# A change to a kernel

A Trainium2 kernel in raw Bass. Each change is traced through the code before it is run; then its result is given, and at the end why.

## The inputs

From the reference program:

~~~python
D_MODEL = 1024
BATCH = 1
SEQ = 256
DEPTH = 1
GRID_W = 64
CTX_LEN = 256
ATT_HEADS = 8
ATT_KV_HEADS = 2
ATT_GROUP = ATT_HEADS // ATT_KV_HEADS
ATT_HEAD_DIM = 64
ATT_WIDTH = ATT_HEADS * ATT_HEAD_DIM
ATT_KV_WIDTH = ATT_KV_HEADS * ATT_HEAD_DIM
WINDOW = 128
BLOCK = 128
ROPE_BASE = 10000.0
HG_WIDTH = D_MODEL // 2
HG_EXPAND = 128
HG_HEADS = HG_WIDTH // HG_EXPAND
CHUNK = 64
D_FF = 2816
N_MOD = 9
IN_WIDTH = ATT_WIDTH + 2 * ATT_KV_WIDTH + 5 * HG_WIDTH + 2 * D_MODEL
EPS = 1e-6
NEG_INF = -1e30
DEPTH_2 = 2
Q_BLOCK = 128
NEG_INF_2 = -1e30
LN_EPS = 1e-5
RMS_EPS = 1e-6
MLA_HEADS = 4
MLA_Q_RANK = 256
MLA_KV_RANK = 128
MLA_NOPE = 64
MLA_ROPE = 32
MLA_V = 64
ROPE_THETA = 10000.0
SB_HEADS = 4
SB_DIM = 64
SW_Q_HEADS = 8
SW_KV_HEADS = 2
SW_DIM = 64
SW_WINDOW = 128
DF_HEADS = 4
DF_DIM = 32
DF_VDIM = 2 * DF_DIM
A_WIDTH = MLA_HEADS * MLA_V
B_WIDTH = SB_HEADS * SB_DIM
C_WIDTH = SW_Q_HEADS * SW_DIM
D_WIDTH = DF_HEADS * DF_VDIM
N_BRANCH = 4
N_EXPERTS = 32
TOP_K = 2
def setup_inputs(seed=0):
    out = dict(first_inputs(seed))
    for name, value in second_inputs(seed + 1).items():
        if name != "x":
            out[name + "_2"] = value
    return out
def setup_inputs(seed=0):
    import zlib
    import numpy as np
    out = dict(_drawn_inputs(seed))
    spreads = {}
    factors = {'norm_pre': 3.391,
     'norm_post': 3.667,
     'attn_sink': 8.0,
     'hgrn_lb_fwd': 4.74,
     'hgrn_lb_bwd': 3.657,
     'hgrn_norm': 4.477,
     'mla_q_norm_2': 8.0,
     'mla_kv_norm_2': 8.0,
     'sw_sinks_2': 7.076,
     'df_lq1_2': 5.989,
     'df_lk1_2': 4.456,
     'df_lq2_2': 8.0,
     'df_lk2_2': 8.0,
     'df_subln_2': 8.0,
     'b_gate_2': 8.0,
     'ln1_b_2': 2.895,
     'ln2_b_2': 3.519}
    for name, (base, spread) in spreads.items():
        noise = np.random.default_rng([zlib.crc32(name.encode()), seed]).standard_normal(out[name].shape)
        drawn = base * np.exp(spread * noise) if base else spread * noise
        out[name] = __import__('jax').numpy.asarray(drawn.astype(out[name].dtype))
    for name, factor in factors.items():
        out[name] = (out[name] * factor).astype(out[name].dtype)
    return out
~~~

## The kernel

This version passes the check below. Parts that the changes do not touch are left out, as marked.

~~~python
import itertools
from collections import namedtuple
from contextlib import ExitStack
import concourse.bass as bass
import numpy as np
from concourse import mybir
P = 128
D = 1024
KD = D // P
T = 256
D_FF = 2816
FT = D_FF // P
EPS = 1e-6
LN_EPS = 1e-5
BANK = 512
HEADS, HD = 8, 64
HG_HEADS = 4
WINDOW = 128
GRID_W = 64
IN1 = dict(aq=0, ak=512, hq=768, hff=1280, hfb=1792, hi=2304, hg=2816, ga=3328, gh=4352)
LEVELS = [64, 32, 16, 8, 4, 2, 1]
NEG = -1e30
LAYERS = 2
ALPHA = (2 * LAYERS) ** 0.25
EXPERTS, GROUPS, PER_GROUP, D_EXPERT = 32, 8, 4, 256
SLOTS_AT = (0, 256, 384, 512, 576, 640, 704, 768)
N_SLOTS = 800
PLACE_COLS = N_SLOTS + 5 * P
# ... lines 29 to 34 stand in the diff
BRANCH_TILES = (2, 2, 4, 2)
HALF = 2048
DENSE = [("c", 0, 4 * 416), ("c", 1, 4 * 416), ("sbqk", 0, HALF), ("sbqk", 1, HALF), ("v", 0, 4 * 384), ("v", 1, 4 * 384),
         ("swq", 0, HALF), ("swq", 1, HALF), ("swk", 0, HALF), ("dfv", 0, HALF), ("dfqk", 0, HALF), ("dfqk", 1, HALF)]
DENSE += [("gate", i, HALF) for i in range(16)]
DENSE += [("br", i, n * D) for i, n in enumerate(BRANCH_TILES)]
DENSE += [("out", i, HALF) for i in range(4)]
N_DENSE = len(DENSE)
DENSE_AT = {(what, i): n for n, (what, i, _) in enumerate(DENSE)}
N_SPLIT = N_DENSE - len(BRANCH_TILES)
DENSE_WIDTH = sum(w for _, _, w in DENSE)
C_Q, C_KV, C_ROPE = 256, 128, 32
TWO_PI_PARTS = (6.28125, 0.0019350051879882812, 3.019916050561733e-07)
ROUND = 1.5 * 2.0 ** 23
COLS = {}
_at = 0
for _name, _n in (("c", 8), ("c_ctx", 8), ("b_ada", 72), ("norm_pre", 24), ("lb_f0", 4), ("lb_f1", 4),
                  ("lb_b0", 4), ("lb_b1", 4), ("hgrn_norm", 4), ("halves", 2), ("quarters", 4),
                  ("rev8", 8), ("tri", 16), ("iota8", 8), ("firsts", 8), ("slots_at", 8), ("tri8", 64), ("layers", 136)):
    COLS[_name] = (_at, _n)
    _at += _n
N_COLS = _at
PER_LAYER_COLS = 68
class Jobs:
    def __init__(self, used):
        self.used = list(used)
    def take(self, *banks):
        jobs = []
        for b in banks:
            jobs.append((b, self.used[b]))
            self.used[b] += 1
        return jobs
class Units:
    SLOTS = 4
    def __init__(self):
        self.dmas = []
    def add(self, n, dmas=1):
        first = len(self.dmas)
        self.dmas += [dmas] * n
        return first
    def loaded(self, u):
        return 16 * sum(self.dmas[v] for v in range(u % self.SLOTS, u + 1, self.SLOTS))
FF_HALVES = FT + FT // 2
EARLY_ADA = 4
def early_units():
    order = [("ada", 0, u) for u in range(EARLY_ADA)]
    ada = EARLY_ADA
    for i in range(11):
        order.append(("in", 1, i))
        for _ in range(2):
            if ada < 18:
                order.append(("ada", 0, ada))
                ada += 1
    order += [("out", 1, i) for i in range(6)]
    order += [("mix", 0, i) for i in range(11)] + [("woa", 0, 0), ("woh", 0, 0), ("wout", 0, 0), ("wout", 0, 1)]
    for what, n in (("in", 11), ("out", 6)):
        order += [(what, 2, i) for i in range(n)]
    return order
MIX = ["hq", "hff", "hi", "ak", "aq", "hfb", "hg", "ga", "ga2", "gh", "gh2"]
def unit_width(unit):
    what, _, i = unit
    return 2048 if (what, i) == ("out", 5) or (what, i) == ("mix", 3) else 4096
FOUR_BEHIND = ((1, 1), (1, 3), (2, 0), (2, 1))
Hidden = namedtuple("Hidden", "rank step station size ins outs first last")
def expert_order():
    units, hidden = [], []
    def add(*unit):
        units.append(unit)
        return len(units) - 1
    def whole(rank, e):
        ins, outs = (add("in", rank, e, 0),), (add("out", rank, e, 0),)
        for station in ((0, 1) if rank == 0 else (rank + 1,)):
            hidden.append(Hidden(rank, e, station, P, ins, outs, e == 0, e == PER_GROUP - 1))
    def pair(rank, j):
        ins, outs = tuple(add("in", rank, j, part) for part in range(2)), (add("out", rank, j, 0),)
        hidden.append(Hidden(rank, j, rank + 1, 64, ins, outs, j == 0, j == 1))
    def four(rank, ins, outs):
        hidden.append(Hidden(rank, 0, rank + 1, 32, tuple(ins), tuple(outs), True, True))
    def one(rank, e, u_in, u_out):
        hidden.append(Hidden(rank, e, rank + 1, P, (u_in,), (u_out,), e == 0, e == PER_GROUP - 1))
# ... lines 115 to 119 left out
    for rank in (1, 2):
        for e in range(PER_GROUP):
            u_in = add("in", rank, e, 0)
            if (rank, e) == (2, 2):
                four(7, ins, [add("out", 7, 0, part) for part in range(2)])
            if (rank, e) in FOUR_BEHIND:
                parts[len(hidden)] = len(ins)
                ins.append(add("in", 7, 0, len(ins)))
            one(rank, e, u_in, add("out", rank, e, 0))
# ... lines 129 to 173 left out
def build_program(nc, io, stop=None):
# ... lines 175 to 188 left out
    with ExitStack() as ctx:
        def sb(name, shape, dt=fp32):
            return ctx.enter_context(nc.sbuf_tensor(name, shape, dt))
        def sem(name):
            return ctx.enter_context(nc.semaphore(name))
# ... lines 194 to 197 left out
        with ExitStack() as raw:
            raw.enter_context(nc.sbuf_tensor("below_x_hi", [P, 4 * 4096 + 4 * D], fp32))
# ... lines 200 to 279 left out
        with ExitStack() as raw:
            TOKENS = raw.enter_context(nc.sbuf_tensor("TOKENS", [P, KD, N_SLOTS], fp32))
        TOKENS_LO = sb("TOKENS_LO", [P, KD, N_SLOTS], fp32r)
# ... lines 283 to 290 left out
        TOK_HI = sb("TOK_HI", [P, KD, T], fp32r)
# ... lines 292 to 526 left out
                J_OX.append(jobs.take(6)[0])
            if n == 0:
                J_G2 += jobs.take(2)
                J_SM.append(jobs.take(0, 1))
            elif n < 5:
                J_G2 += jobs.take(0)
                J_SM.append(jobs.take(1, 2, 3, 0))
            else:
                J_BR0 += jobs.take(0)
                J_BR1 = jobs.take(1, 2, 3, 7)
            J_PB.append(jobs.take(*[4 + i % 2 for i in range(4 if kind == "sw" else 2)]))
            J_OV.append(jobs.take(6)[0])
        J_BR2 = jobs.take(0, 4, 5, 1)
        J_OX.append(jobs.take(6)[0])
        J_BR = [J_BR0, J_BR1, J_BR2, jobs.take(2, 3, 7, 0)]
        J_OUT2 = jobs.take(4, 5, 1, 6)
        J_XT2 = jobs.take(2, 3, 7, 0)
        J_ROUTE = jobs.take(3)
        J_ROUTE2 = jobs.take(2)
        J_PLACE = jobs.take(3)
        J_GATHER = [jobs.take(4 + k % 4)[0] for k in range(KD)]
        J_GATES = jobs.take(1)[0]
        J_GATHER2 = [jobs.take(4 + k % 4)[0] for k in range(KD)]
        J_PT2 = [jobs.take(6 + i % 2)[0] for i in range(5)]
        MOE_UNITS, HIDDEN, FOUR_PARTS = expert_order()
        N_UNITS, N_HIDDEN = len(MOE_UNITS), len(HIDDEN)
        SLOT_UNITS = [len(range(s, N_UNITS, RING2)) for s in range(RING2)]
        FOUR = next(n for n, h in enumerate(HIDDEN) if h.size == 32)
        FOUR_AT = min(FOUR_PARTS)
        DOWN_BANKS = ((2, 3), (4, 5), (2, 3), (6, 7), (6, 7), (6, 7), (6, 7), (6, 7), (4, 5))
        J_UP, J_TURN, J_DOWN, J_SCATTER = [], [], {}, {}
        SCATTERS, DOWN_DONE = [], []
        waiting = []
        for n in range(N_HIDDEN + 1):
            if n == FOUR_AT:
                J_UP_FOUR = jobs.take(4)[0]
            if n < N_HIDDEN:
                J_UP.append(J_UP_FOUR if n == FOUR else jobs.take(n % 2)[0])
            steps, done = [], None
            if n:
                J_TURN.append(jobs.take((n - 1) % 2)[0])
                h = HIDDEN[n - 1]
                if h.first:
                    J_DOWN[h.station] = jobs.take(*DOWN_BANKS[h.station])
                steps, waiting = waiting, []
                if h.last:
                    done = h.station
                    waiting = [(done, t, half) for t in range(2) for half in range(2)]
            for station, t, half in steps:
                J_SCATTER[station, t, half] = jobs.take(DOWN_BANKS[station][half])[0]
            SCATTERS.append(steps)
            DOWN_DONE.append(done)
        LAST_SCATTER = waiting
        for station, t, half in LAST_SCATTER:
            J_SCATTER[station, t, half] = jobs.take(DOWN_BANKS[station][half])[0]
        J_XT3 = jobs.take(0, 1, 2, 3)
        up_uses, out_uses = {}, {}
        for n, h in enumerate(HIDDEN):
            for u in h.ins:
                up_uses[u] = n
            for u in h.outs:
                out_uses[u] = n
        FREED, free_counts = [], [0] * RING2
        for u in range(N_UNITS):
            n = up_uses.get(u, out_uses.get(u))
            if u in up_uses and u == HIDDEN[n].ins[-1]:
                FREED.append(("full", J_UP[n]))
            elif u in out_uses and HIDDEN[n].last:
                FREED.append(("full", J_DOWN[HIDDEN[n].station][1]))
# ... lines 596 to 602 stand in the diff
        for r in SPLIT_RANKS:
            first = next(n for n in EXPERT_STARTS if HIDDEN[n].rank == r)
            TOKENS_AT.setdefault(1 if r == 0 else next(n for n in EXPERT_STARTS if HIDDEN[n].rank == 1) - 2, []).append(r)
        BEFORE_TANH, AFTER_TANH = [[] for _ in HIDDEN], [[] for _ in HIDDEN]
        for x, n in enumerate(EXPERT_STARTS):
            AFTER_TANH[n - 1] = [(x, "in", q) for q in range(4)] + AFTER_TANH[n - 1]
            (BEFORE_TANH[FOUR] if n == FOUR - 1 else AFTER_TANH[n]).extend((x, "out", q) for q in range(4))
        PIECE_NUMBER = {}
        for n in range(N_HIDDEN):
            for piece in BEFORE_TANH[n] + AFTER_TANH[n]:
                PIECE_NUMBER[piece] = len(PIECE_NUMBER)
        N_PIECES, N_SPLIT_STEPS = len(PIECE_NUMBER), sum(SPLIT_STEP)
        EXPERT_OF = {n: x for x, (a, b) in enumerate(zip(EXPERT_STARTS, EXPERT_ENDS)) for n in range(a, b + 1)}
        LAYER_USES = [n - m for n, m in zip(jobs.used, before_layers)]
        def at(L, job):
            bank, use = job
            return bank, L * LAYER_USES[bank] + use
        def loaded(eng, u):
            eng.wait_ge(slot_loaded[u % 4], units.loaded(u))
            return ring[:, u % 4, :]
        def frees(u):
            return EARLY[u][0] not in SPLIT or u in LAST_FOUR
        def frees_until(u):
            return sum(frees(v) for v in range(u % 4, u + 1, 4))
        def released(eng, u):
            if u >= 4:
                what, n, i = EARLY[u - 4]
                if frees(u - 4):
                    eng.wait_ge(slot_free[u % 4], frees_until(u - 4))
                else:
                    eng.wait_ge(*HALF_DONE[n][2 * i + 1 if what == "in" else min(FT + 2 * i + 1, FF_HALVES - 1)])
            return ring[:, u % 4, :]
        def release(u):
            nc.tensor.drain().then_inc(slot_free[u % 4], 1)
        def half_of(n, h):
            u = UNIT["in", n, h // 2] if h < FT else UNIT["out", n, (h - FT) // 2]
            return u, slice(h % 2 * 2048, h % 2 * 2048 + 2048)
        def halves_before(n, h):
            return (n - 1) * FF_HALVES + h
        def hid_hi(f):
            return HID_HI[:, f % 4, :] if f % 4 < 2 else HT_HI[:, f % 4 - 2, :]
        def dense_unit(L, what, i=0):
            return U_LAYERS + L * N_DENSE + DENSE_AT[what, i]
        def split_number(L, n):
            return L * N_SPLIT + (n if n < DENSE_AT["br", 0] else n - len(BRANCH_TILES))
        MOE_SLOTS = [(U_LAYERS + N_DENSE + s) % 4 for s in range(4)]
        freed_so_far = [frees_until(U_LAYERS - 4 + (s - U_LAYERS) % 4) for s in range(4)]
        DENSE_DONE, MOE_DONE = {}, {}
        def next_free(s):
            freed_so_far[s] += 1
            return slot_free[s], freed_so_far[s]
        def last_of(L, job):
            bank, use = at(L, job)
            return bank_full[bank], use + 1
        for L in range(LAYERS):
            for n, (what, i, _) in enumerate(DENSE):
                job = None
                if what == "c":
                    job = J_C[1]
                elif what == "v":
                    job = J_VTOK[1] if i else None
                elif what == "out":
                    job = (None, J_OUT2[1], J_OUT2[3], J_OUT2[3])[i]
                elif what == "br":
                    job = J_BR[i][3]
                else:
                    job = dict(sbqk=J_SBQK, swq=J_SWQ, swk=J_SWK, dfv=J_DFV, dfqk=J_DFQK, gate=J_G2)[what][i]
                DENSE_DONE[L, n] = last_of(L, job) if job else next_free(dense_unit(L, what, i) % 4)
# ... lines 671 to 740 left out
        SBQT = region(14592, 2, T)
        SBKZ = region(15104, 4, T)
        SWQT = region(16128, 4, T)
        SWKZ = region(17152, 4, T)
        DFQT = region(18176, 2, T)
        DFKZ = region(18688, 8, T)
        LCOLS = region(20736, 36)
        LN_COLS = region(20896, 4, KD)
        HBIAS = region(20800, 32)
        SINK2 = region(20864, 8)
        SUBG = region(20880, 1)
        NEG_LAM = region(20884, 1)
        SPARE = X[:, 2:4, :].rearrange("p t n -> p (t n)")
        POS_ROW_I = SPARE[:, 0:T].bitcast(i32)
        POS_ROW = SPARE[:, T:2 * T]
        POS_ROW_GAP = SPARE[:, 2 * T:4 * T].rearrange("p (t n) -> p t n", t=2)
        LAMS = SPARE[:, 1024:1280].rearrange("p (i l n) -> p i l n", i=4, l=LAYERS)
        angle = SPARE[:, 1280:1344].rearrange("p (t a n) -> p t a n", t=2, a=2)
        turns = SPARE[:, 1344:1408].rearrange("p (t a n) -> p t a n", t=2, a=2)
        PB = [X[:, 2:4, :].rearrange("p t (a n) -> p (t a) n", n=T), HT[:, :, T:2 * T]]
        SB_E, SB_L = PB
        MERGED2 = region(11264, KD, T)
        MERGED2_LO, MERGED2_HI = [HT_HI[:, :, :].rearrange("p k n -> p (k n)")[:, i * HALF:(i + 1) * HALF]
                                  .rearrange("p (k n) -> p k n", k=KD) for i in range(2)]
        HIDG = region(0, 2, T)
        HIDT = region(512, T)
        ROUTE = region(1024, 64)
        LOGITS = region(2816, T)
        BIASED = region(1152, 16, 4)
        PAIR = region(1280, 16, 8)
        GROUP = region(1408, 16)
        GMAX = region(1440, 8)
        PICK = region(1472, 16)
        CMP = region(1536, 16, 4, 4)
        CMP2 = region(1792, 16, 4, 4)
        RANK = region(2048, 16, 4)
        GW = region(2176, 2, EXPERTS + PER_GROUP)
        SLOT = region(2304, 2)
        COUNT = region(2320, GROUPS)
        BEHIND = region(2336, 2, GROUPS)
        RANKG = region(2352, GROUPS)
        FIRST = region(2360, GROUPS)
        STARTS = region(2368, GROUPS)
        IS_RANK = region(2432, GROUPS, GROUPS)
        IS_RANK2 = region(2496, GROUPS, GROUPS)
        MORE = region(2560, GROUPS, GROUPS)
        MORE2 = region(2624, GROUPS, GROUPS)
        GATES = region(2688, STATIONS, PER_GROUP)
        GATES2 = region(2728, 4, 2, 2)
        GATE_OF = region(2744, 4, 2)
        GATES4 = region(2752, PER_GROUP)
        GATE_OF4 = region(2756, 1)
        SOFT = [("mla", 0), ("mla", 1), ("sw", 0), ("sw", 1), ("df", 0), ("df", 1)]
        MAPS = dict(mla=4, sw=8, df=8)
        OUT_HEADS = dict(mla=4, sw=8, df=4)
        SCALE = dict(mla=MLA_DIM ** -0.5, sw=HD ** -0.5, df=32.0 ** -0.5)
        BRANCH = dict(mla=0, sb=1, sw=2, df=3)
        def gate_part(i):
            return X[:, 2 + i // 2, i % 2 * BANK:i % 2 * BANK + BANK].rearrange("p (a n) -> p a n", a=2)
        def piece_parts(piece):
            x, what, q = piece
            h = HIDDEN[EXPERT_STARTS[x]]
            s = (h.ins if what == "in" else h.outs)[0] % RING2
            if what == "in":
                cut = slice(q * D, (q + 1) * D)
                return RING[s][:, cut], IN_HI[q], RING_LO[s][:, cut]
            cut = slice(q % 2 * D + q // 2 * BANK, q % 2 * D + q // 2 * BANK + BANK)
            return by_two(RING[s][:, cut]), OUT_HI[q], by_two(RING_LO[s][:, cut])
# ... lines 809 to 815 stand in the diff
            how, until = FREED[u]
            if how == "free":
                eng.wait_ge(moe_free[u % RING2], L * free_counts[u % RING2] + until)
            else:
                eng.wait_ge(bank_full[until[0]], at(L, until)[1] + 1)
        def probs_before(n):
            return sum(OUT_HEADS[kind] // 2 for kind, _ in SOFT[:n])
        def maps_before(n):
            return sum(MAPS[kind] for kind, _ in SOFT[:n])
        N_MAPS, N_PAIRS = maps_before(6), probs_before(6)
        @block.sync
        def _(sp):
            def load(u, dst, src, g=0):
                sp.dma_start(dst, src).then_inc(slot_loaded[u % 4], 16)
            at_row = [0]
            for unit in EARLY:
                at_row.append(at_row[-1] + P * unit_width(unit))
            def early(first, n):
                for u in range(first, first + n):
                    width = unit_width(EARLY[u])
                    v = released(sp, u)[:, 0:width]
                    load(u, v, io["early"][at_row[u]:at_row[u + 1]].rearrange("(p n) -> p n", p=P))
            def const(dst, src):
                sp.dma_start(dst, src).then_inc(late_loaded, 16)
            sp.dma_start(X[:, 0:2, :], io["x"].rearrange("(t p) n -> p t n", p=P)).then_inc(tokens_loaded, 16)
            sp.dma_start(X[:, 2:4, :], io["ctx"].rearrange("(t p) n -> p t n", p=P)).then_inc(tokens_loaded, 16)
            early(0, EARLY_ADA + 1)
            for g, j in enumerate((2, 2, 5, 8)):
                const(G[:, g, :], io["b_ada"][j * D:(j + 1) * D].partition_broadcast(P))
            const(MASK_F, io["pair_masks"])
            const(reset[:, :], io["reset"])
            const(window[:, :, :], io["window"])
            const(rope1[:, :, :, :], io["rope"].rearrange("p t (a n) -> p t a n", a=2))
            const(sink1[:, :], io["attn_sink"].partition_broadcast(P))
            const(later[:, :], io["later"])
            const(w_router[:, :, :], io["w_router"].rearrange("(k p) n -> p k n", p=P))
            const(router_bias[:, :], io["router_bias"].partition_broadcast(P))
            const(inv_freq[:, :], io["inv_freq"])
            const(lam_init[:, :], io["lam_init"])
            for l in range(LAYERS):
                const(sink2[:, l, :], io["sw_sinks"][l, :].partition_broadcast(P))
            const(pos_i[:, :], io["pos_cols"])
            first = EARLY_ADA + 1
            early(first, UNIT["out", 1, 4] - first)
            sp.wait_ge(*HALF_DONE[1][FT - 1])
            for n in range(3):
                sp.dma_start(NORM_POST[:, n, :], io["norm_post"][n, :].partition_broadcast(P)).then_inc(norm_post_loaded, 16)
            first = UNIT["out", 1, 4]
            early(first, U_LAYERS - first)
            for L in range(LAYERS):
                def dense(first, n):
                    for i in range(first, first + n):
                        u, width = U_LAYERS + L * N_DENSE + i, DENSE[i][2]
                        if i >= 4:
                            sp.wait_ge(*DENSE_DONE[L, i - 4])
                        elif L:
                            sp.wait_ge(*MOE_DONE[L - 1, u % 4])
                        else:
                            sp.wait_ge(slot_free[u % 4], frees_until(u - 4))
                        at_row = P * (L * DENSE_WIDTH + sum(w for _, _, w in DENSE[:i]))
                        load(u, ring[:, u % 4, 0:width], io["l_dense"][at_row:at_row + P * width].rearrange("(p n) -> p n", p=P))
                dense(0, DENSE_AT["br", 0])
                sp.wait_ge(layer_start, L + 1)
                dense(DENSE_AT["br", 0], N_DENSE - DENSE_AT["br", 0])
                sp.wait_ge(x_ready, 8)
                sp.wait_ge(order_ready, L + 1)
                firsts = {}
                for u, (what, rank, step, part) in enumerate(MOE_UNITS):
                    if rank not in firsts:
                        firsts[rank] = sp.value_load(order_of[0:1, rank:rank + 1], min_val=0, max_val=EXPERTS - PER_GROUP)
# ... lines 886 to 896 left out
                    if rank < 3:
                        e, count, width = step, 1, KD * BANK if what == "in" else 2 * D
                    elif rank < 7:
                        e, count, width = 2 * step, 2, 4 * BANK if what == "in" else 2 * D
# ... lines 901 to 905 left out
                    row = L * (EXPERTS * P) + firsts[rank] * P + e * P
# ... lines 907 to 914 left out
        def _(se):
# ... lines 916 to 1010 left out
            def key_decay(d, i):
                tile = TILES[d][i]
                cut = slice(tile * P, tile * P + P)
# ... lines 1014 to 1025 left out
            def query_decay(d):
# ... lines 1027 to 1029 left out
                else:
                    for h in range(HG_HEADS):
                        for tile in range(2):
                            cut = slice(tile * P, tile * P + P)
# ... lines 1034 to 1132 left out
            for L in range(LAYERS):
# ... lines 1134 to 1258 left out
                for t, i in ((0, 0), (0, 1), (1, 1)):
                    job = J_XT2[2 * t + i]
                    filled(se, at(L, job))
                    for k in range(4 * i, 4 * i + 4):
                        last = act(TOKENS[:, k, t * P:t * P + P], PS[job[0]][:, k % 4 * P:(k % 4 + 1) * P], ACT.Identity,
# ... lines 1264 to 1270 left out
                for k in range(1, KD, 2):
                    scaled(TOKENS[:, k, 0:BANK], J_GATHER[k], k, BANK)
                def beside(n):
                    if n == 0:
                        for k in range(1, KD, 2):
                            scaled(TOKENS[:, k, BANK:], J_GATHER2[k], k, N_SLOTS - BANK)
# ... lines 1277 to 1284 left out
                def round_piece(piece):
                    x, what, q = piece
                    h = HIDDEN[EXPERT_STARTS[x]]
                    unit_loaded(se, L, (h.ins if what == "in" else h.outs)[0])
                    if x:
                        last_use = EXPERT_ENDS[x - 1]
                        if what == "out":
                            unit_freed(se, L, HIDDEN[last_use].outs[0])
                        elif q < 2:
                            se.wait_ge(up_half_done, L * N_SPLIT_STEPS + sum(SPLIT_STEP[:last_use + 1]))
# ... lines 1295 to 1298 left out
                for n in range(N_HIDDEN + 1):
                    if n and SPLIT_STEP[n - 1]:
# ... lines 1301 to 1403 left out
        def _(ve):
# ... lines 1405 to 1520 left out
            def post(ev, t, J, g, buf, count):
                tiles = len(J) // 2
                for half in range(2):
                    cut = slice(half * BANK, half * BANK + BANK)
# ... lines 1525 to 1726 left out
            for b in range(2):
# ... lines 1728 to 1734 left out
                cut = slice(b * 8, b * 8 + 8)
# ... lines 1736 to 1828 left out
            for i in range(4):
                t, k = i // 2, 4 * (i % 2)
                ve.wait_ge(x_hi_ready, i + 1)
                own = slice(t * P, t * P + P)
                tt(HT_LO[:, k:k + 4, own], cat(J_XT[i], 4, P), X_HI[:, k:k + 4, own], ALU.subtract).then_inc(*free(J_XT[i]))
# ... lines 1834 to 1836 left out
            for L in range(LAYERS):
# ... lines 1838 to 2097 left out
                for half in range(2):
                    cut = slice(half * BANK, half * BANK + BANK)
# ... lines 2100 to 2109 left out
                for k in range(4):
                    last = ts(TOKENS[:, k, P:2 * P], PS[job[0]][:, k * P:(k + 1) * P], LN_COLS[:, 0, k:k + 1],
# ... lines 2112 to 2151 left out
                def expert_weights():
# ... lines 2153 to 2165 left out
                    rank = RANK.rearrange("p (t g) e -> p t (g e)", t=2)
                    nc.vector.reduce_sum(GMAX[:, 4:6], rank, X_AXIS)
# ... lines 2168 to 2170 left out
                    for t in range(2):
                        ts(GW[:, t, 0:EXPERTS], rank[:, t, :], GMAX[:, 4 + t:5 + t], 0.5, ALU.mult, ALU.mult)
                    ve.drain()
                    own = GW[:, :, 0:EXPERTS].rearrange("p t (g e) -> p t e g", e=PER_GROUP)
                    nc.vector.reduce_sum(GW[:, :, EXPERTS:], own, X_AXIS)
# ... lines 2176 to 2208 left out
                for c in (slice(0, BANK), slice(BANK, PLACE_COLS)):
# ... lines 2210 to 2215 left out
                for k in range(0, KD, 2):
                    scaled(TOKENS[:, k, 0:BANK], J_GATHER[k], k, BANK)
# ... lines 2218 to 2233 left out
                def add(station, t, half):
                    cut = slice(half * BANK, half * BANK + BANK)
# ... lines 2236 to 2238 left out
                def subtract_tokens(r):
                    ve.wait_ge(tokens_rounded, L * len(SPLIT_RANKS) + SPLIT_RANKS.index(r) + 1)
# ... lines 2241 to 2246 left out
                for n in range(N_HIDDEN + 1):
                    if n and SPLIT_STEP[n - 1]:
                        ve.wait_ge(hidt_rounded, L * N_SPLIT_STEPS + sum(SPLIT_STEP[:n]))
                        tt(HIDT_PARTS[:, 1, :], PS[J_TURN[n - 1][0]][:, 0:T], HIDT_PARTS[:, 0, :],
                           ALU.subtract).then_inc(*free(J_TURN[n - 1]))
                    if n < N_HIDDEN:
                        for piece in BEFORE_TANH[n]:
                            subtract_piece(piece)
                        h, ps = HIDDEN[n], PS[J_UP[n][0]]
                        if h.size == P:
                            by = GATES[:, h.station, h.step:h.step + 1]
                        elif h.size == 64:
                            by = GATE_OF[:, h.rank - 3, h.step:h.step + 1]
# ... lines 2260 to 2266 left out
                    if n == 0:
                        for k in range(0, KD, 2):
                            scaled(TOKENS[:, k, BANK:], J_GATHER2[k], k, N_SLOTS - BANK)
                    for r in TOKENS_AT.get(n, ()):
                        subtract_tokens(r)
                    for step in SCATTERS[n][:2]:
                        add(*step)
# ... lines 2274 to 2276 left out
                    for step in SCATTERS[n][2:]:
                        add(*step)
# ... lines 2279 to 2283 left out
                    if DOWN_DONE[n] is not None:
                        for half in range(2):
                            job = J_DOWN[DOWN_DONE[n]][half]
                            ve.wait_ge(down_rounded, L * (2 * STATIONS) + 2 * FINISHED.index(DOWN_DONE[n]) + half + 1)
                            cut = slice(half * BANK, half * BANK + BANK)
# ... lines 2289 to 2296 left out
                def residual(layer, own=range(2)):
                    ve.wait_ge(rows2_loaded, layer * 32 + 32)
                    for t in own:
# ... lines 2300 to 2312 left out
        def _(pe):
# ... lines 2314 to 2389 left out
            def ffn_out(n, J, tiles, after=lambda m, done: None):
# ... lines 2391 to 2396 left out
                for m, some in steps:
# ... lines 2398 to 2401 left out
                    for t in some:
                        own = slice(t * P, t * P + P)
                        for a in range(2):
                            f = 2 * m + a
                            for half in range(2):
                                job, to = J[half * tiles + t], slice(half * BANK, half * BANK + BANK)
                                last = three(PS[job[0]][:, :], hid_hi(f)[:, own], HID_LO[:, f, own], w_hi[:, a, to], w_lo[:, a, to],
# ... lines 2409 to 2497 left out
            def pair_scores(J, k_of, q_of):
                for tile in range(2):
                    ps = acquire(pe, J[tile])
                    for h in range(HG_HEADS):
                        cut = slice(tile * P, tile * P + P)
# ... lines 2503 to 2543 left out
            for t in range(2):
                ps = acquire(pe, J_O[t])
                cut = slice(t * P, t * P + P)
# ... lines 2547 to 2637 left out
            for L in range(LAYERS):
# ... lines 2639 to 2666 left out
                def features(job, what, i):
                    w_hi, w_lo = split_unit(what, i, KD, 256)
                    ps = take(job)
                    for a in range(2):
                        cut = slice(a * P, a * P + P)
# ... lines 2672 to 2675 left out
                def tokens_half(outs, what, i, width, x_hi, x_lo, jobs=None, ready=None):
                    w_hi, w_lo = split_unit(what, i, 4, width)
                    for t in range(2):
                        own = slice(t * P, t * P + P)
                        for k in range(4):
# ... lines 2681 to 2683 left out
                            last = three(outs[t], x_hi[:, kk, own], x_lo[:, kk, own], w_hi[:, k, :], w_lo[:, k, :],
# ... lines 2685 to 2691 left out
                for k, t in [(k, t) for t in range(2) for k in range(KD)] if L == 0 else [(k, t) for k in range(KD) for t in range(2)]:
# ... lines 2693 to 2695 left out
                    own, (w_hi, w_lo) = slice(t * P, t * P + P), halves[k // 4]
                    last = three(outs[t], X_HI[:, k, own], HT_LO[:, k, own], w_hi[:, k % 4, :], w_lo[:, k % 4, :],
# ... lines 2698 to 2730 left out
                for t in range(2):
                    own = slice(t * P, t * P + P)
                    for k in range(KD):
                        last = three(ps[:, t * T:(t + 1) * T], X_HI[:, k, own], HT_LO[:, k, own], w_hi[:, k, :], w_lo[:, k, :],
# ... lines 2735 to 2788 left out
                def scores(n):
                    kind, b = SOFT[n]
                    cut = slice(b * P, b * P + P)
# ... lines 2792 to 2808 left out
                def outputs(n):
                    kind, b = SOFT[n]
                    side, heads = n % 2, OUT_HEADS[kind]
                    step = 2 if kind == "df" else 1
                    def to_keys(i):
# ... lines 2814 to 2818 left out
                        for a in range(2):
                            for kt in range(2):
                                c = (2 * a + kt) * P
                                last = tr(ps[:, c:c + P], PB[side][:, (2 * i + a) * step, kt * P:kt * P + P], ident[:, :])
# ... lines 2823 to 2888 left out
                    pe.wait_ge(merged2_split, L * 4 + k // 2 + 1)
                for half in range(2):
                    own = J_OUT2[2 * half:2 * half + 2]
                    outs = [take(own[t])[:, :] for t in range(2)]
                    if half == 0:
                        for i in range(2):
                            tokens_half(outs, "out", i, BANK, MERGED2_HI, MERGED2_LO, own if i else None, merged_parts_ready)
                    else:
                        halves = [split_unit("out", 2 + i, 4, BANK) for i in range(2)]
                        for t in range(2):
                            cut = slice(t * P, t * P + P)
                            for k in range(KD):
                                w_hi, w_lo = halves[k // 4]
                                last = three(outs[t], MERGED2_HI[:, k, cut], MERGED2_LO[:, k, cut], w_hi[:, k % 4, :], w_lo[:, k % 4, :],
                                             k == 0, k == KD - 1, tokens_first=True)
                            last.then_inc(*full(own[t]))
                for t in range(2):
                    pe.wait_ge(x_normed, L * 4 + t + 1)
                    for i in range(2):
                        ps = take(J_XT2[2 * t + i])
                        for k in range(4):
                            c = (4 * i + k) * P
                            last = tr(ps[:, k * P:(k + 1) * P], X[:, t, c:c + P], ident[:, :])
                        last.then_inc(*full(J_XT2[2 * t + i]))
                ps = take(J_ROUTE[0])
                for t in range(2):
                    taken(J_XT2[2 * t])
                    taken(J_XT2[2 * t + 1])
                    for k in range(KD):
                        last = mm(ps[0:EXPERTS, t * P:t * P + P], w_router[:, k, :], TOKENS[:, k, t * P:t * P + P],
                                  start=k == 0, stop=k == KD - 1)
                last.then_inc(*full(J_ROUTE[0]))
                taken(J_ROUTE[0])
                ps = take(J_ROUTE2[0])
                for t in range(2):
                    last = mm(ps[:, t * EXPERTS:(t + 1) * EXPERTS], LOGITS[0:EXPERTS, t * P:t * P + P],
                              ident[0:EXPERTS, 0:EXPERTS], start=True, stop=True)
                last.then_inc(*full(J_ROUTE2[0]))
                pe.wait_ge(picks_ready, L + 1)
                ps = take(J_PLACE[0])
                picks = [PICK[:, t * GROUPS:(t + 1) * GROUPS] for t in range(2)]
                mm(ps[:, 0:GROUPS], later[:, :], picks[0], start=True, stop=False)
                mm(ps[:, 0:GROUPS], ones[:, :], picks[1], start=False, stop=True)
                mm(ps[:, GROUPS:2 * GROUPS], later[:, :], picks[1], start=True, stop=True)
                mm(ps[:, 2 * GROUPS:3 * GROUPS], ones[:, :], picks[0], start=True, stop=False)
                mm(ps[:, 2 * GROUPS:3 * GROUPS], ones[:, :], picks[1], start=False, stop=True).then_inc(*full(J_PLACE[0]))
                pe.wait_ge(places_ready, L * 2 + 1)
                def gather(J, c0, c1):
                    for k in range(KD):
                        ps = take(J[k])
                        for t in range(2):
                            for part in range(2):
                                last = mm(ps[:, 0:c1 - c0], X_PARTS[:, part, t, k * P:k * P + P], PLACE[:, t, c0:c1],
                                          start=t == part == 0, stop=t == part == 1)
                        last.then_inc(*full(J[k]))
                def places(station, t):
                    c = station * P if station < 4 else N_SLOTS + (station - 4) * P
                    return PLACE[:, t, c:c + P].bitcast(fp32)
                gather(J_GATHER, 0, BANK)
                def weights(u):
                    pe.wait_ge(moe_loaded[u % RING2], L * (16 * SLOT_UNITS[u % RING2]) + 16 * (u // RING2 + 1))
                    return RING[u % RING2]
                def freed(u, last):
                    if FREED[u][0] == "free":
                        last.then_inc(moe_free[u % RING2], 1)
                def pieces_ready(n, what, q):
                    pe.wait_ge(expert_split, L * N_PIECES + PIECE_NUMBER[EXPERT_OF[n], what, q] + 1)
                    return piece_parts((EXPERT_OF[n], what, q))[1:]
                def split_up(n, part):
# ... lines 2958 to 2963 stand in the diff
                        w_hi, w_lo = pieces_ready(n, "in", q)
                        for a in range(2):
                            k, cut = 2 * q + a, slice(a * BANK, a * BANK + BANK)
                            last = three(ps[:, :], TOK_HI[:, k, own], TOKENS_LO[:, k, slots], w_hi[:, cut], w_lo[:, cut],
                                         k == 0, k == KD - 1, tokens_first=True)
                    last.then_inc(*(full(J_UP[n]) if part else (up_half_done, 1)))
                def split_down(n):
                    h = HIDDEN[n]
                    taken(J_TURN[n])
                    for half in range(2):
                        job = J_DOWN[h.station][half]
                        ps = take(job) if h.first else PS[job[0]]
                        for f in range(2):
                            w_hi, w_lo = pieces_ready(n, "out", 2 * half + f)
                            cut = slice(f * P, f * P + P)
                            last = three(by_two(ps[:, :]), HIDT_PARTS[:, 0, cut], HIDT_PARTS[:, 1, cut], w_hi, w_lo,
                                         h.first and f == 0, h.last and f == 1, tokens_first=True)
                        if h.last:
                            last.then_inc(*full(job))
                    if not h.last and h.station != 0:
                        freed(h.outs[-1], last)
                def up(n, part):
                    if SPLIT_STEP[n]:
                        return split_up(n, part)
                    h = HIDDEN[n]
                    tiles, slots = P // h.size, SLOTS_AT[h.rank] + (P if h.station == 1 else 0)
                    if tiles > 1:
                        pe.drain()
                    ps = take(J_UP[n]) if part == 0 else PS[J_UP[n][0]]
                    ins = h.ins if tiles == 1 else h.ins[part * tiles // 2:(part + 1) * tiles // 2]
                    for i, u in enumerate(ins):
                        ks = KD // 2 // len(ins)
                        k0 = part * KD // 2 + i * ks
                        w = weights(u)[:, :].rearrange("p (e k n) -> p e k n", e=tiles, n=BANK)
                        for k in range(k0, k0 + ks):
                            for a in range(tiles):
                                lhs = TOKENS[:, k, slots:slots + h.size]
                                rhs = w[:, a, k if tiles == 1 else k - k0, :]
                                q = a * h.size
                                if tiles == 1:
                                    last = mm(ps[:, :], lhs, rhs, start=k == 0, stop=k == KD - 1)
                                else:
                                    last = mm(ps[q:q + h.size, :], lhs, rhs, start=k == 0, stop=k == KD - 1, tile_position=(0, q))
                        if tiles > 1 and u != h.ins[-1]:
                            freed(u, last)
                    if part == 1:
                        last.then_inc(*full(J_UP[n]))
                    if tiles > 1:
                        pe.drain()
                def four_part(i):
                    h = HIDDEN[FOUR]
                    pe.drain()
                    ps = take(J_UP[FOUR]) if i == 0 else PS[J_UP[FOUR][0]]
                    w = weights(h.ins[i]).rearrange("p (e k n) -> p e k n", e=PER_GROUP, n=BANK)
                    for k in range(2 * i, 2 * i + 2):
                        for a in range(PER_GROUP):
                            q = a * h.size
                            last = mm(ps[q:q + h.size, :], TOKENS[:, k, SLOTS_AT[7]:SLOTS_AT[7] + h.size], w[:, a, k % 2, :],
                                      start=k == 0, stop=k == KD - 1, tile_position=(0, q))
                    if i < PER_GROUP - 1:
                        freed(h.ins[i], last)
                    else:
                        last.then_inc(*full(J_UP[FOUR]))
                    pe.drain()
                def turn(n):
                    if n == FOUR:
                        taken(J_UP[n])
                    ps = take(J_TURN[n])
                    for f in range(2):
                        last = tr(ps[:, f * P:f * P + P], HIDG[:, n % 2, f * P:f * P + P], ident[:, :])
                    last.then_inc(*full(J_TURN[n]))
                def down(n):
                    if SPLIT_STEP[n]:
                        return split_down(n)
                    h = HIDDEN[n]
                    tiles = P // h.size
# ... lines 3040 to 3043 left out
                    for half in range(2):
                        job = J_DOWN[h.station][half]
                        ps = take(job) if h.first else PS[job[0]]
                        cut = slice(half * BANK, half * BANK + BANK)
                        for f in range(2):
                            for a in range(tiles):
                                q = a * h.size
                                lhs = HIDT[:, f * P + q:f * P + q + h.size]
# ... lines 3052 to 3054 left out
                                else:
                                    last = mm(ps[q:q + h.size, :], lhs, w[a // 2][:, a % 2, f, cut], start=start, stop=stop,
# ... lines 3057 to 3090 left out
                for n in range(N_HIDDEN + 1):
# ... lines 3092 to 3099 left out
                    if n < N_HIDDEN and n != FOUR:
                        up(n, 1)
                        give_back(HIDDEN[n].ins)
# ... lines 3103 to 3110 left out
                    for step in SCATTERS[n][:2]:
                        scatter(*step)
                    if n:
                        down(n - 1)
                        give_back(HIDDEN[n - 1].outs)
                    for step in SCATTERS[n][2:]:
                        scatter(*step)
                for step in LAST_SCATTER:
                    scatter(*step)
# ... lines 3120 to 3127 left out
def early_weights(a):
# ... lines 3129 to 3133 left out
    for what, n, i in early_units():
# ... lines 3135 to 3148 left out
        assert part.size == P * unit_width((what, n, i))
# ... lines 3150 to 3179 left out
    data = {n: a[n][0] for n in _VECTORS}
# ... lines 3181 to 3189 left out
        data[n] = a[n + "_2"]
# ... lines 3191 to 3202 left out
        data[n] = k[n]
    data = {n: np.ascontiguousarray(v) for n, v in data.items()}
# ... lines 3205 to 3212 left out
~~~

## The check

Each version is built for the chip and then run in the instruction-level simulator with its race detector on. The run must end, and the outputs must be finite and agree with the reference within bounds. A version can fail by a data race, a semaphore race, a deadlock, NaN or inf, wrong values, a read of memory that it has not written, or a refusal by the build. The simulator fills memory that was never written with NaN and refuses most reads of bytes that still belong to an earlier tile.

## Change 1, to the kernel above

~~~diff
--- before.py
+++ after.py
@@ -29,6 +29,7 @@
 STATIONS = 9
 RING2 = 7
 SPLIT_RANKS = (0, 1, 2)
+RAW_EXPERTS = ((0, 0), (2, 1), (2, 3))
 MLA_HEADS, MLA_DIM = 4, 96
 IN2_WIDTH = 2720
 IN2 = dict(c=0, sbqk=416, sbv=928, swq=1184, swk=1696, swv=1824, dfqk=1952, dfv=2464)
@@ -596,7 +597,7 @@
             else:
                 free_counts[u % RING2] += 1
                 FREED.append(("free", free_counts[u % RING2]))
-        SPLIT_STEP = [h.size == P and h.rank in SPLIT_RANKS and (h.rank, h.step) != (0, 0) for h in HIDDEN]
+        SPLIT_STEP = [h.size == P and h.rank in SPLIT_RANKS and (h.rank, h.step) not in RAW_EXPERTS for h in HIDDEN]
         EXPERT_STARTS = [n for n in range(N_HIDDEN) if SPLIT_STEP[n] and HIDDEN[n].ins != HIDDEN[n - 1].ins]
         EXPERT_ENDS = [n for n in range(N_HIDDEN) if SPLIT_STEP[n] and (n + 1 == N_HIDDEN or HIDDEN[n].ins != HIDDEN[n + 1].ins)]
         TOKENS_AT = {}
@@ -809,7 +810,8 @@
         def token_parts(r):
             own = slice(0, T) if r == 0 else slice((r - 1) * P, r * P)
             cut = slice(SLOTS_AT[r], SLOTS_AT[r] + (T if r == 0 else P))
-            return TOKENS[:, :, cut], TOK_HI[:, :, own], TOKENS_LO[:, :, cut]
+            low = slice(0, P) if r == 2 else cut
+            return TOKENS[:, :, cut], TOK_HI[:, :, own], TOKENS_LO[:, :, low]
         def unit_loaded(eng, L, u):
             eng.wait_ge(moe_loaded[u % RING2], L * (16 * SLOT_UNITS[u % RING2]) + 16 * (u // RING2 + 1))
         def unit_freed(eng, L, u):
@@ -2958,6 +2960,8 @@
                     h = HIDDEN[n]
                     own = slice((h.station if h.rank == 0 else h.rank - 1) * P, (h.station + 1 if h.rank == 0 else h.rank) * P)
                     slots = slice(SLOTS_AT[h.rank] + (P if h.station == 1 else 0), SLOTS_AT[h.rank] + (2 * P if h.station == 1 else P))
+                    if h.rank == 2:
+                        slots = slice(0, P)
                     pe.wait_ge(tokens_split, L * len(SPLIT_RANKS) + SPLIT_RANKS.index(h.rank) + 1)
                     ps = take(J_UP[n]) if part == 0 else PS[J_UP[n][0]]
                     for q in (2 * part, 2 * part + 1):
~~~

### Trace

1. Hunks in order.
- `RAW_EXPERTS` is a new tuple: (0,0), (2,1), (2,3).
- `SPLIT_STEP` becomes False for rank 2, steps 1 and 3. `EXPERT_STARTS`, `EXPERT_ENDS`, `PIECE_NUMBER`, `N_PIECES` and `N_SPLIT_STEPS` follow from it.
- `token_parts(2)` puts its low part in `TOKENS_LO[:, :, 0:128]` instead of 384:512.
- `split_up` reads rank 2's low part from 0:128.

2. Why is the low part moved? `TOKENS` is allocated inside `with ExitStack() as raw`, which closes before `TOKENS_LO = sb(...)` with the same shape and 4-byte elements. The printed scopes therefore indicate the same bytes, with the split done in place. A raw `up` for rank 2 reads `TOKENS[:, k, slots:slots + h.size]`, slots 384:512. The old subtraction would have left only residues there. The new one writes 0:128, so 384:512 keep full values. Ranks 0 and 1 write 0:256 and 256:384.

3. Does the new write at 0:128 hit a live reader? The expert matmuls that read it are rank 0, step 0, station 0 (raw), and steps 1..3, station 0 (`TOKENS_LO`). The full step order is partly left out. `TOKENS_AT` places ranks 1 and 2 together, two steps before rank 1's first split step. In the passing code, ranks 1 and 2 also overwrite `TOK_HI` at 0:128 and 128:256, the same columns that rank 0's stations 0 and 1 use. The rounding must therefore follow rank 0's last `three` reads of both halves. Those same matmuls read `TOKENS_LO` 0:128. `subtract_tokens(2)` first waits `tokens_rounded >= L*3 + 3`, the increment behind that rewrite. The ordering that protects `TOK_HI` covers the new write; the body of the rounding is left out.

4. Do writer and reader agree? The write has shape [128, 8, 128] from inputs of shape [128, 8, 128]. `split_up` waits `tokens_split >= L*3 + 3` and then reads `slots = slice(0, P)`. Its `own` is 128:256, which matches `token_parts(2)`. The input 384:512 and output 0:128 do not overlap partially. Partitions start at 0 for all operands. This closes.

5. Do the piece lists stay consistent? Rank 1 starts at some n=s, giving s..s+3. Then (2,0) is s+4, (2,1) is s+5, FOUR is s+6, (2,2) is s+7 and (2,3) is s+8. Starts and ends at the tail are now s..s+4 and s+7. For s+7, the "in" pieces stand in `AFTER_TANH[s+6]` and the "out" pieces in `AFTER_TANH[s+7]`. `BEFORE_TANH[FOUR]` is empty because s+5 is no start. `EXPERT_OF` has keys for both remaining rank 2 split steps; `pieces_ready` is called for split steps only.

6. Can (2,2) overwrite `IN_HI` or `OUT_HI` too early, or wait for ever? Its `last_use` is s+4. For q<2, `up_half_done` waits on `sum(SPLIT_STEP[:s+5])`, which is exactly the increments through (2,0). The raw (2,1) does not increment it and is not counted. For the out pieces, `unit_freed` takes (2,0)'s out unit, of kind "free". `split_down` increments it through `freed(h.outs[-1], last)`, since `not h.last` and station is 3. (2,1) uses neither buffer. This closes.

7. Are raw weights whole? Only units in `EXPERT_STARTS` are cut into pieces, so the ring slots of (2,1) and (2,3) stay as loaded. `weights(u)` waits for the slot's count. The in units are freed by `full(J_UP[n])`, which raw `up` with part 1 gives. (2,3)'s out unit is freed by `J_DOWN[3][1]`. The final increment in raw `down` is left out; pair stations already pass through it with `h.last`.

8. Is station 3's sum intact? Banks 6 and 7 receive (2,0) split, (2,1) raw, (2,2) split, (2,3) raw. Only (2,0) starts the group. The PSUM page of the Trainium skill says a matmul without the first flag adds where the bit is set. Both forms cover the same 512 columns. FOUR uses banks 4 and 5, so it does not clear these. Rank 0 already mixes raw and split forms.

9. HIDT hand-over: `if n and SPLIT_STEP[n - 1]` and the prefix sum in the `hidt_rounded` wait both use the changed list, so raw steps drop out of writer and waiter together. `turn(n)` takes bank n%2, which for every step but FOUR also orders it behind the gate read of `J_UP[n]`. The copy of HIDT and its wait are left out, but split-to-raw and raw-to-split transitions existed around FOUR.

10. The next layer rewrites `TOKENS` 0:128 after `J_XT2` transposes, which come later on the TensorE queue than (2,2)'s reads, and matmuls complete in program order. This closes.

11. No fault is found. The riskiest access is rank 2's low write into slots 0:128. It is closed by the `tokens_rounded` wait, which already stands behind the reuse of rank 0's `TOK_HI`. Raw fp32 products should lose no accuracy. The residual risk lies in the unprinted raw `down` tail for a full-size last step. The forecast is a pass.

Verdict before the run: it passes the check (chance of passing: 85 in 100).

### Result

The version passed the check. It also gave the right result on a Trainium2 chip.

## Why change 1 passed

A near version read memory that it had not written, or went out of bounds:

~~~text
RuntimeError: Attempt to read data for sbuf tensor TOKENS (id: 80) accessed memory that's potentially conflicting with
  - TOKENS_LO (line 192, 
~~~

From that version to this one:

~~~diff
--- before.py
+++ after.py
@@ -811,5 +811,6 @@
             own = slice(0, T) if r == 0 else slice((r - 1) * P, r * P)
             cut = slice(SLOTS_AT[r], SLOTS_AT[r] + (T if r == 0 else P))
-            return TOKENS[:, :, cut], TOK_HI[:, :, own], TOKENS_LO[:, :, cut]
+            low = slice(0, P) if r == 2 else cut
+            return TOKENS[:, :, cut], TOK_HI[:, :, own], TOKENS_LO[:, :, low]
         def unit_loaded(eng, L, u):
             eng.wait_ge(moe_loaded[u % RING2], L * (16 * SLOT_UNITS[u % RING2]) + 16 * (u // RING2 + 1))
@@ -2960,4 +2961,6 @@
                     own = slice((h.station if h.rank == 0 else h.rank - 1) * P, (h.station + 1 if h.rank == 0 else h.rank) * P)
                     slots = slice(SLOTS_AT[h.rank] + (P if h.station == 1 else 0), SLOTS_AT[h.rank] + (2 * P if h.station == 1 else P))
+                    if h.rank == 2:
+                        slots = slice(0, P)
                     pe.wait_ge(tokens_split, L * len(SPLIT_RANKS) + SPLIT_RANKS.index(h.rank) + 1)
                     ps = take(J_UP[n]) if part == 0 else PS[J_UP[n][0]]
~~~

`TOKENS` is allocated inside `with ExitStack() as raw`. `TOKENS_LO = sb(...)` follows with the same shape, and the message calls their memory conflicting. Splitting a rank in place therefore leaves only its low parts in those slots.

The change makes rank 2 use both forms. Experts (2,0) and (2,2) still go through `split_up`, but (2,1) and (2,3) read `TOKENS[:, k, slots:slots + h.size]` at slots 384:512, after the split.

`low = slice(0, P) if r == 2 else cut` keeps slots 384:512 whole by sending rank 2's residues to 0:128, and `slots = slice(0, P)` makes `split_up` read them there. Both lines are needed.

The near version lacks exactly these two, and its run stopped on a read of `TOKENS` conflicting with `TOKENS_LO`. The likely reader is raw `up` of (2,1), since the message prints no instruction. The rule on stale bytes comes from the check's statement and the message.

The new place, 0:128, held rank 0's station 0 residues. `TOKENS_AT` splits ranks 1 and 2 together, two steps before rank 1's first split step. That rounding already overwrites both halves of `TOK_HI`, which rank 0's matmuls read beside `TOKENS_LO`. `ve.wait_ge(tokens_rounded, ...)` puts the subtraction behind it. The wait that orders the rounding is left out, so that ordering is inferred and agrees with the clean run.

The trace in hindsight. The forecast was right. Step 2 decided it: it read the shared bytes from the allocation scopes and saw that raw experts need 384:512 whole, which the near version's message confirms. Steps 3 and 4 closed the new place and matched writer with reader.



Step 3 inferred the order of the rounding after rank 0's reads; its body is left out. Steps 7 and 9 rested on the unprinted tail of `down` and the unprinted copy into `HIDT`. The simulator run settles these for the check, and the separate chip result gives the right output there.

To carry over. When some experts of a rank return from the split path to raw reads of `TOKENS` after the split, check that the split no longer writes its low parts over that rank's slots. Then check that the new place is free of earlier readers and that both `token_parts` and `split_up` name it.
